# A change to a kernel

A Trainium2 kernel in raw Bass. Each change is traced through the code before it is run; then its result is given, and at the end why.

## The inputs

From the reference program:

~~~python
D_MODEL = 1024
BATCH = 1
SEQ = 256
DEPTH = 2
CTX_LEN = 256
GRID_W = 64
HEAD_DIM = 64
D_MIX = D_MODEL
SSD_WIDTH = 3 * D_MIX // 8
SSD_HEADS = SSD_WIDTH // HEAD_DIM
SSD_GROUPS = 2
SSD_STATE = 64
SSD_CHUNK = 128
HYENA_WIDTH = D_MIX // 4
HYENA_ORDER = 2
HYENA_BANDS = 16
HYENA_POS_DIM = 1 + 2 * HYENA_BANDS
HYENA_FILTER_HIDDEN = 64
MLSTM_WIDTH = D_MIX - SSD_WIDTH - HYENA_WIDTH
MLSTM_HEADS = MLSTM_WIDTH // HEAD_DIM
MLSTM_CHUNK = 128
SHORT_CONV = 3
N_GROUPS = 4
EXPERTS_PER_GROUP = 8
N_EXPERTS = N_GROUPS * EXPERTS_PER_GROUP
TOP_K_IN_GROUP = 2
EXPERT_HIDDEN = 256
N_MOD = 6
EPS = 1e-6
SSD_CONV_CH = SSD_WIDTH + 2 * SSD_GROUPS * SSD_STATE
IN_SIZES = (SSD_WIDTH, SSD_CONV_CH, 2 * SSD_HEADS, (HYENA_ORDER + 1) * HYENA_WIDTH,
            2 * MLSTM_WIDTH, MLSTM_WIDTH, MLSTM_WIDTH, 4 * MLSTM_HEADS)
IN_COLS = sum(IN_SIZES)
kernel_name = 'hybrid_ssd_hyena_mlstm_hmoe_dit'
~~~

The reference program's inputs, by name, type and shape:

~~~text
x: float32 [1, 256, 1024]
c: float32 [1, 1024]
ctx: float32 [1, 256, 1024]
c_ctx: float32 [1024]
w_mod: float32 [2, 1024, 6144]
b_mod: float32 [2, 6144]
norm1_w: float32 [2, 1024]
norm2_w: float32 [2, 1024]
w_in: float32 [2, 1024, 3364]
w_out: float32 [2, 1024, 1024]
ssd_conv_w: float32 [2, 3, 640]
ssd_conv_b: float32 [2, 640]
ssd_dt_bias: float32 [2, 2, 6]
ssd_a_log: float32 [2, 2, 6]
ssd_d: float32 [2, 6]
ssd_norm_w: float32 [2, 384]
hy_conv_w: float32 [2, 3, 768]
hy_conv_b: float32 [2, 768]
hy_pos_w1: float32 [2, 33, 64]
hy_pos_b1: float32 [2, 64]
hy_pos_w2: float32 [2, 64, 64]
hy_pos_b2: float32 [2, 64]
hy_pos_w3: float32 [2, 64, 1024]
hy_freq: float32 [2, 64]
hy_decay: float32 [2, 2, 2, 256]
hy_skip: float32 [2, 2, 256]
ml_conv_w: float32 [2, 3, 768]
ml_conv_b: float32 [2, 768]
ml_gate_b: float32 [2, 2, 2, 6]
ml_norm_w: float32 [2, 384]
grp_router_w: float32 [2, 1024, 4]
grp_router_b: float32 [2, 4]
exp_router_w: float32 [2, 1024, 32]
exp_router_b: float32 [2, 32]
moe_w_gate: float32 [2, 4, 8, 1024, 256]
moe_w_up: float32 [2, 4, 8, 1024, 256]
moe_w_down: float32 [2, 4, 8, 256, 1024]
final_norm_w: float32 [1024]
~~~

## The kernel

This version passes the check below. Parts that the changes do not touch are left out, as marked.

~~~python
from contextlib import ExitStack
import itertools
import concourse.bass as bass
from concourse import mybir
import numpy as np
F32 = mybir.dt.float32
U32 = mybir.dt.uint32
I32 = mybir.dt.int32
BF16 = mybir.dt.bfloat16
ALU = mybir.AluOpType
ACT = mybir.ActivationFunctionType
AX = mybir.AxisListType
# ... lines 13 to 17 left out
NT = 4
GRID_W = 64
# ... lines 20 to 30 left out
EPS = 1e-6
COL_Z, COL_XBC, COL_DT = 0, MIXW, MIXW + SSD_CH
COL_HY = COL_DT + 2 * HEADS
COL_QK = COL_HY + 3 * HYW
COL_V = COL_QK + 2 * MIXW
COL_O = COL_V + MIXW
COL_G = COL_O + MIXW
NEG = -1.0e30
MAGIC = 12582912.0
BANKS = 8
SLOTS = 4
MOE_SLOTS = 8
RELOADED = (6, 7, 0, 1, 2, 3, 4, 5)
ONCE = ((8, 17, 9, 13, 10, 16, 15, 14), (11, 8, 17, 9, 12, 13, 10, 16, 15, 14))
FIRST_ORDER = ((8, 17, 9, 6, 13, 7, 0, 1, 2, 3, 10, 16, 15, 4, 5, 14), (11, 8, 17, 9, 12, 6, 13, 7, 0, 1, 2, 3, 10, 16, 15, 4, 5, 14))
PLACES = 18
MOST_PAIRS = 2 * NT * P
ITEM_ROWS = 64
MORE_ITEMS = (MOST_PAIRS - EXPERTS) // ITEM_ROWS
MOST_BLOCKS = -(-NT * P // ITEM_ROWS)
ITEMS = EXPERTS + MORE_ITEMS
EXTRA = (1, 0)
AHEAD = 3
FILTER_ITEMS = (8, 10, 12, 14, 15, 17)
INPROJ_MODS = 9
LAST_MOD_UNIT = 6
MOD_BUFFER = {0: 0, 1: 1, 3: 0, 4: 1, 2: 0, 5: 1}
NOWHERE = 4096.0
LAST_IN_TAPS = 24
# ... lines 60 to 99 left out
class Tally:
    def __init__(self, at, first):
        self.at, self.first, self.count, self.sems = at, first, {}, {}
# ... lines 103 to 107 left out
    def due(self, name):
        assert self.first or name in self.at, name
        sem, value = self.at.get(name, ("dve_done", 1000))
        return self.sems[sem], value
def build(nc, A, out, at, first):
    tally = Tally(at, first)
    tick, due = tally.tick, tally.due
    with ExitStack() as ctx:
        def sb(name, cols, dt=F32):
            return ctx.enter_context(nc.sbuf_tensor(name, [P, cols], dt))
# ... lines 118 to 120 left out
        pe_done, act_done, dve_done = sem("pe_done"), sem("act_done"), sem("dve_done")
# ... lines 122 to 186 left out
        index = sb("index", 2, U32)
        if not first:
            print("sbuf left", nc.sbuf_bytes_remaining)
        w3 = ktok[:, 0:1024]
        cols, dcb = hyT[:, 1024:1024 + NT * 4 * P], hfilt[:, 2048:2048 + NT * 4 * 3]
# ... lines 192 to 207 left out
        modc_v = modc[:, :].rearrange("p (l m k s) -> p l m k s", l=DEPTH, m=6, s=2)
        ab_v = ab[:, :].rearrange("p (n k s) -> p n k s", n=4, s=2)
        grow_v = grow[:, :].rearrange("p (s d) -> p s d", s=2)
        xbc_v = xbc[:, :].rearrange("p (b n) -> p b n", n=512)
        qk_v = qkT[:, :].rearrange("p (b n) -> p b n", n=512)
        hy_v = hyT[:, :].rearrange("p (b n) -> p b n", n=512)
        z_v = ztok[:, :].rearrange("p (t c) -> p t c", t=NT)
        o_v = otok[:, :].rearrange("p (t c) -> p t c", t=NT)
        va_v = vaug[:, :].rearrange("p (t h c) -> p t h c", t=NT, h=HEADS)
        xtok_v = xtok[:, :].rearrange("p (t c) -> p t c", t=NT)
# ... lines 218 to 224 stand in the diff
        RL16 = hfilt[:, 512:768].bitcast(BF16)
        trio_v = trio16[:, :].rearrange("p (b h) -> p b h", b=4)
        big_v = big[:, :].rearrange("p (r n) -> p r n", n=512)
        U, SP, CUM, EX, ES, ND, MX, RL, RS = (big_v[:, r, :] for r in range(9))
        t1, t2, t3 = (ysum[:, 512 * r:512 * r + 512] for r in range(3))
        xn_v = big[:, 0:4096].rearrange("p (t d) -> p t d", t=NT)
        taps_v = qkT[:, 1024:3072].rearrange("p (t e o c) -> p t e o c", t=2, e=2, o=2)
        tabs_v = [a.rearrange("p (e o c) -> p e o c", e=2, o=2) for a in (hyT[:, 1024:2048], hyT[:, 2048:3072])]
        hid_a, hid_b, hid_c = (ysum[:, 256 * r:256 * r + 256] for r in range(3))
        sc_v = wv[:, :].rearrange("p (u j n) -> p u j n", u=2, j=4)
# ... lines 235 to 290 left out
        def _(sp):
# ... lines 292 to 307 left out
            def parameters(l):
# ... lines 309 to 325 left out
                for d in range(2):
                    for copy in range(3):
                        s0, m0 = 32 * d + 8 * copy, 64 + 32 * d + 8 * copy
                        fetch(g, gcolp[s0:s0 + HEADS, 0:1], A["ssd_dt_bias"][l, d].unsqueeze(1))
                        fetch(g, gcolp[m0:m0 + HEADS, 0:1], A["ml_gate_b"][l, d, 1].unsqueeze(1))
                        fetch(g, gcolp[m0:m0 + HEADS, 1:2], A["ml_gate_b"][l, d, 0].unsqueeze(1))
                        fetch(g, gcolp[s0:s0 + HEADS, 2:3], A["ssd_a_log"][l, d].unsqueeze(1))
# ... lines 333 to 345 left out
            def hidden_parameters(l):
# ... lines 347 to 349 left out
                for c, name in enumerate(("hy_pos_b1", "hy_pos_b2", "hy_freq")):
                    fetch(h, hcol[0:FH, c:c + 1], A[name][l].unsqueeze(1))
# ... lines 352 to 374 left out
            def inproj_weights(l):
                win = A["w_in"][l].rearrange("(p k) n -> p k n", k=KB)
                early = mods_of_inproj(l)
                for name, c0, n in (("hy", COL_HY, 768), ("qk", COL_QK, 768), ("xbc", COL_XBC, 640),
                                    ("v", COL_V, 384), ("z", COL_Z, 384), ("o", COL_O, 384)):
                    for q in range((n + 255) // 256):
# ... lines 381 to 383 left out
                        if (l, name, q) == (0, "hy", 0):
                            parameters(0)
                            router_parameters(0)
                        if (l, name, q) == (0, "hy", 1):
# ... lines 388 to 394 left out
            for l in range(DEPTH):
# ... lines 396 to 421 left out
                def expert(n):
                    name, s, w = ("expert", l, n), places[n], (wgt, wup, wdn)[n % 3]
                    at[("slot", name)] = s
                    src = w[n // 3] if n < 3 * EXPERTS else w[bass.ds(extra, 1)].rearrange("e p n -> (e p) n")
                    if s < MOE_SLOTS:
                        held[s] = name
                    c0 = 0
                    for piece in pieces[s]:
                        c1 = c0 + piece.shape[-1]
                        sp.dma_start(piece, src[:, c0:c1]).then_inc(
# ... lines 432 to 440 stand in the diff
                for q in range(4):
                    weight(("wout", l, q), wo[:, :, 256 * q:256 * q + 256], KB)
# ... lines 443 to 450 stand in the diff
                    elif s == 7:
                        sp.wait_ge(*due(("ml out", l, MIX_ORDER[l][-1])))
                    elif s < SLOTS:
                        sp.wait_ge(*due(("used", held[s])))
                    elif s in (10, 15, 16):
                        sp.wait_ge(*due(("x attended", l, MIX_ORDER[l][-1])))
                    elif s == 14:
                        for u in range(2):
                            sp.wait_ge(*due(("h2 written", l, u)))
                    else:
                        sp.wait_ge(*due(("made", ("h2 rows", l, MIX_ORDER[l][-1], 1))))
                    expert(first.index(s))
# ... lines 463 to 467 left out
                for n in range(len(first), matrices):
                    sp.wait_ge(*due(("used", ("expert", l, behind[n]))))
                    if n == len(first):
# ... lines 471 to 476 left out
                    expert(n)
# ... lines 478 to 507 left out
        def _(pe):
# ... lines 509 to 522 left out
            def busy(b, n):
                for _ in range(n):
                    mm(b[:, 256:512].rearrange("p (a n) -> p a n", a=2), ident[:, :],
                       ident[:, :].unsqueeze(1).broadcast_to([P, 2, P]))
# ... lines 527 to 547 left out
            def filter_step(l, n, parts=range(4)):
# ... lines 549 to 552 left out
                elif n == 1:
# ... lines 554 to 558 left out
                elif n == 2:
# ... lines 560 to 567 left out
                elif n == 3:
# ... lines 569 to 573 left out
                elif n == 4:
# ... lines 575 to 588 left out
            for l in range(DEPTH):
# ... lines 590 to 615 left out
                def input_columns(k, s):
                    b = product(("h1", l, k, s))
                    pe.wait_ge(*due(("xn", l, 1, 2 * s + 1)))
# ... lines 619 to 628 left out
                else:
                    small_columns()
                    blocks = [product(("h1", l, k, 1)) for k in range(KB)]
                    for t in range(2):
# ... lines 633 to 635 left out
                        pe.wait_ge(*due(("xn", l, 1, 2 + t)))
# ... lines 637 to 678 left out
                def token_major(name, tiles, bank=None):
                    pe.wait_ge(*due(("load", (name, l, 0))))
                    pe.wait_ge(*due(("load", (name, l, 1))))
                    for t in tiles:
                        b = product((name, l, t), bank)
                        for q, (c0, c1) in enumerate(((0, 256), (256, 384))):
                            w = slot((name, l, q), KB)
                            for k in range(KB):
                                last = mm(b[:, c0:c1], hT_v[:, k, t * P:(t + 1) * P], w[:, k, 0:c1 - c0],
                                          k == 0, k == KB - 1)
                        used = [("used", (name, l, q)) for q in range(2)] if t == NT - 1 else []
                        last.then_inc(pe_done, made((name, l, t), *used))
                streams = range(0 if l == 0 else 1, 2)
                def hyena_tokens(o):
                    for s in streams:
                        b = product(("hz", l, o, s))
                        pe.wait_ge(*due(("hy z", l, o)))
# ... lines 696 to 706 left out
                def hyena_back(o):
                    if l == 0:
                        pe.wait_ge(*due(("consts_in",)))
                    for c in range(2):
                        b = product(("yt", l, o, c))
                        pe.wait_ge(*due(("yf", l, o)))
                        for s in streams:
                            for r in range(2):
                                for q in range(2):
                                    last = mm(b[:, s * L + r * P:s * L + (r + 1) * P],
                                              zs_v[:, 2 * q + r, s * L + c * P:s * L + (c + 1) * P], inv_v[:, q, r, :],
                                              q == 0, q == 1)
                        last.then_inc(pe_done, made(("yt", l, o, c)))
# ... lines 720 to 732 left out
                def scan_columns(c):
                    b = product(("cols", l, c))
# ... lines 735 to 737 left out
                    last.then_inc(pe_done, made(("cols", l, c)))
# ... lines 739 to 743 left out
                def weights_of(u):
# ... lines 745 to 748 left out
                    def segment_rows(n, bank):
                        b = product(("w", l, u, n), bank)
                        mm(b[:, :], ident16[:, :], mask_v[:, d:d + 1, :].broadcast_to([P, 4, P]), True, False)
                        for i4 in range(4):
                            m, h = (4 * n + i4) // 6, (4 * n + i4) % 6
                            last = mm(b[:, i4 * P:(i4 + 1) * P], trio_v[:, 2 * m + d, h:h + 1].broadcast_to([P, P]), RL16[:, ck],
# ... lines 755 to 767 left out
                for q in range(3):
                    channel_major("hy", 6, q, lambda blk: n0)
# ... lines 770 to 772 left out
                hyena_tokens(0)
                if l:
                    pe.wait_ge(*due(("h1T", l, 0)))
                gate_sums()
                channel_major("qk", 6, 0, lambda blk: n0)
                hyena_spectra(0)
                channel_major("qk", 6, 1, lambda blk: n0 if blk < 3 else 0)
                hyena_back(0)
                channel_major("qk", 6, 2, lambda blk: 0)
                hyena_tokens(1)
                channel_major("xbc", 5, 0, lambda blk: 0)
# ... lines 784 to 792 stand in the diff
                            tokens(n)
                        else:
                            scan_columns(n - NT)
                        if n == 2 * NT - 1:
                            decay_columns()
                            pe.wait_ge(*due(("split", l)))
                            pe.wait_ge(*due(("silu qk", l, 2)))
# ... lines 800 to 810 stand in the diff
                    for blk in range(3):
                        last = nc.tensor.transpose(b[:, blk * P:(blk + 1) * P], ys_v[:, t, blk * P:(blk + 1) * P],
                                                   ident[:, :])
                    last.then_inc(pe_done, made(("yst", l, t)))
                    b = product(("ymt", l, t))
                    pe.wait_ge(*due(("ml out", l, t)))
                    for blk in range(3):
                        last = nc.tensor.transpose(b[:, blk * P:(blk + 1) * P], hs_v[:, t, blk * P:(blk + 1) * P],
                                                   ident[:, :])
                    last.then_inc(pe_done, made(("ymt", l, t)))
                def outputs_of(u):
# ... lines 822 to 864 left out
                for u in range(len(units)):
# ... lines 866 to 870 left out
                    if (l, u) == (1, 0):
                        token_major("v", (2, 3))
                    if (l, u) == (1, 1):
                        tokens(2)
                        tokens(3)
                        token_major("z", (2,))
                    if (l, u) == (1, 2):
                        token_major("z", (3,))
                        token_major("o", (2,))
                    if (l, u) == (1, 3):
                        token_major("o", (3,))
# ... lines 882 to 888 left out
                def gate_rows(n):
                    if (l, n) == (1, 1):
                        b = product(("grow", l, n, 1, 0))
                        pe.wait_ge(*due(("gate bias", l, n)))
                        for q in range(2):
                            last = mm(b[64 * q:64 * q + 64, :], gate_four[:, 0:1].broadcast_to([P, 64]),
# ... lines 895 to 897 left out
                    for s in streams:
                        for q in range(2):
                            b = product(("grow", l, n, s, q))
                            pe.wait_ge(*due(("gate bias", l, n)))
                            mm(b[:, :], gate_four[:, 1 - s:2 - s].broadcast_to([P, P]),
                               modrow(3 * n + 2)[:, 512 * q:512 * q + 512]).then_inc(pe_done, made(("grow", l, n, s, q)))
                order = MIX_ORDER[l]
                def out_quarter(t, half, q, b):
                    pe.wait_ge(*due(("load", ("wout", l, 2 * half + q))))
                    for tile in (t,) if l or t < 2 else order[2:]:
                        pe.wait_ge(*due(("read", ("ymt", l, tile))))
                    pe.wait_ge(*due(("hy z", l, 2)))
# ... lines 910 to 917 left out
                def normed_columns(t):
                    for half in range(2):
# ... lines 920 to 922 left out
                        pe.wait_ge(*due(("xn", l, 2, t)))
# ... lines 924 to 941 left out
                def rank_of(b, t):
                    mm(b[:, 32 * t:32 * t + 32], tri, chosen_v[:, t, :], t == t0, t == t0)
                    return mm(b[:, 32 * t + 32:160].rearrange("p (n e) -> p n e", e=32), ones[:, :],
                              chosen_v[:, t:t + 1, :].broadcast_to([P, NT - t, 32]), t == t0, t == NT - 1)
# ... lines 946 to 948 left out
                for n, t in enumerate(order):
# ... lines 950 to 954 left out
                    elif l == 0:
# ... lines 956 to 961 left out
                    elif l:
# ... lines 963 to 1002 left out
                def gathered(j):
# ... lines 1004 to 1007 left out
                    r0 = j % 4 // 2 * R
                    for k in range(KB):
                        last = nc.tensor.transpose(b[:, k * R:(k + 1) * R], rows_v[r0:r0 + R, j % 2, k * P:(k + 1) * P],
                                                   ident[r0:r0 + R, r0:r0 + R])
                    last.then_inc(pe_done, made(("gathered", l, j)))
                def gate_up(j):
                    keys = [("expert", l, 3 * j + y) for y in range(2)]
# ... lines 1015 to 1032 left out
                def down(j):
                    key = ("expert", l, 3 * j + 2)
# ... lines 1035 to 1044 left out
                for j in range(items_now):
# ... lines 1046 to 1051 left out
                    if l + 1 < DEPTH and j in FILTER_ITEMS[:5]:
                        filter_step(l + 1, FILTER_ITEMS.index(j))
# ... lines 1054 to 1103 left out
        def _(pool):
# ... lines 1105 to 1110 left out
            for l in range(DEPTH):
                t0 = 0 if l == 0 else 2
                for n in range(2):
                    m = 3 * n + 2
                    pool.wait_ge(*due(("modrow", l, 4 * m + 3)))
                    pool.dma_start(modrow(m)[2:3, :], A["b_mod"][l:l + 1, m * D:(m + 1) * D]).then_inc(
                        gate_bias_in[l][n], tick(f"gate_bias{l}{n}_in", ("gate bias", l, n), by=16))
# ... lines 1118 to 1125 left out
                def rows(j):
                    r0 = j % 4 // 2 * R
                    gather(rows_v[r0:r0 + R, j % 2, :], token_of[0:R, j:j + 1]).then_inc(
# ... lines 1129 to 1144 left out
                with pool.If(flag != 0):
# ... lines 1146 to 1151 left out
                    with pool.Fori(0, MORE_ITEMS - EXTRA[l]) as i:
                        pool.wait_ge(more_pe[l], i * MORE_PRODUCTS + 1)
                        nc.gpsimd.tensor_copy(index[:, 0:1], token_of[:, bass.ds(i + EXPERTS + EXTRA[l], 1)])
                        pool.drain()
                        gather(rows_v[0:R, 1, :], index[0:R, 0:1]).then_inc(more_rows_in[l], 16)
                        pool.wait_ge(more_dve[l], i * MORE_DVE[l] + MORE_DVE[l])
                        nc.gpsimd.tensor_copy(index[:, 1:2], pair_of[:, bass.ds(i + EXPERTS + EXTRA[l], 1)])
                        pool.drain()
                        scatter(res_v[:, 0, :], index[:, 1:2]).then_inc(more_rows_out[l], 16)
# ... lines 1161 to 1163 left out
        def _(act):
            step, bank, stage_end = consumer("act", act, "act_done")
            def fn(o, i, f, *names, **k):
                step(nc.scalar.activation(o, i, f, **k), *names)
# ... lines 1168 to 1171 left out
            def mod_rows(l, n):
# ... lines 1173 to 1178 left out
                fn(modrow(n // 4)[:, 256 * (n % 4):256 * (n % 4) + 256], bank(("mod", l, n))[:, 0:256], ACT.Copy,
                   ("read", ("mod", l, n)), ("modrow", l, n))
            def filter_step(l, n):
# ... lines 1182 to 1184 left out
                elif n == 2:
# ... lines 1186 to 1193 left out
            for l in range(DEPTH):
# ... lines 1195 to 1211 left out
                def input_columns(k, s, *names):
                    act.wait_ge(*due(("made", ("h1", l, k, s))))
                    b, o = bank(("h1", l, k, s)), hT_v[:, k, s * L:(s + 1) * L]
                    fn(o, b[:, 0:L], ACT.Identity, ("read", ("h1", l, k, s)), *names,
                       scale=ab_v[:, 0, k, 1 - s:2 - s], bias=ab_v[:, 1, k, 1 - s:2 - s])
# ... lines 1217 to 1228 left out
                else:
                    input_squares(2)
                    input_roots(2, 1)
                    fn(xn_v[:, 2, :], x_v[:, 2, :], ACT.Copy, ("xn", l, 1, 2), scale=small[:, 6:7])
# ... lines 1233 to 1247 left out
                def filter_input(o):
                    for s in streams:
# ... lines 1250 to 1254 left out
                        fn(zt_v[:, :, s * L:(s + 1) * L], b[:, :].rearrange("p (t c) -> p t c", t=2), ACT.Copy,
                           ("read", ("hz", l, o, s)), *names)
                def odd_spectra(o):
                    for q in range(2):
                        act.wait_ge(*due(("made", ("zf", l, o, q, 1))))
                        fn(zs_v[:, 2 * q + 1, n0:512], bank(("zf", l, o, q, 1))[:, n0:512], ACT.Copy,
# ... lines 1261 to 1267 left out
                for blk in range(6):
# ... lines 1269 to 1273 left out
                    if blk == 1:
# ... lines 1275 to 1278 left out
                        fn(t2, t1, ACT.Ln, ("g3", l), bias=1.0)
# ... lines 1280 to 1288 left out
                def v_rows(t):
                    act.wait_ge(*due(("made", ("v", l, t))))
                    b = bank(("v", l, t))
                    fn(va_v[:, t, :, 0:HD], b[:, 0:384].rearrange("p (h c) -> p h c", h=HEADS), ACT.Copy,
                       ("read", ("v", l, t)))
                def scan_rows():
                    act.wait_ge(*due(("g4", l)))
                    fn(EX, U, ACT.Exp)
                    for c in range(NT):
                        fn(ES[:, c * P:(c + 1) * P], RS[:, c * P:(c + 1) * P], ACT.Exp, bias=small[:, 8 + c:9 + c])
                    fn(ND[64:128, :], MX[64:128, :], ACT.Exp, ("rows", l), scale=-1.0)
                def tokens(c):
                    act.wait_ge(*due(("made", ("xtok", l, c))))
                    b = bank(("xtok", l, c))
                    fn(xtok_v[:, c, :], b[:, :], ACT.Copy, ("read", ("xtok", l, c)))
                    act.wait_ge(*due(("made", ("ktok", l, c))))
                    b = bank(("ktok", l, c))
# ... lines 1306 to 1314 stand in the diff
                    for j in range(2):
                        r_ = slice(64 * j, 64 * j + 64)
                        fn(dcb_v[r_], by_row[r_, :, :, 3 * j:3 * j + 3], ACT.Copy, *([("read", ("dcb", l))] if j else []))
                def z_rows(t):
                    act.wait_ge(*due(("made", ("z", l, t))))
                    fn(z_v[:, t, :], bank(("z", l, t))[:, 0:384], ACT.Silu, ("read", ("z", l, t)))
                def o_rows(t):
                    act.wait_ge(*due(("made", ("o", l, t))))
                    fn(o_v[:, t, :], bank(("o", l, t))[:, 0:384], ACT.Sigmoid, ("read", ("o", l, t)))
                units = [(i, d, i if d == 0 else BACK[i]) for i in range(NT) for d in range(2)]
                def segments(u):
                    i, d, c = units[u]
                    if c < t0:
                        return
                    if u >= 2 and units[u - 2][2] >= t0:
                        act.wait_ge(*due(("made", ("mn", l, u - 2))))
                    for n in range(3):
                        act.wait_ge(*due(("made", ("w", l, u, n))))
                        b = bank(("w", l, u, n))
                        for i4 in range(4):
                            m, j, q = (4 * n + i4) // 6, (4 * n + i4) // 3 % 2, (4 * n + i4) % 3
# ... lines 1336 to 1348 stand in the diff
                            tokens(n)
                        else:
                            scan_columns(n - NT)
                        if n == 2 * NT - 1:
                            decay_columns()
                            segments(0)
# ... lines 1355 to 1365 stand in the diff
                       accum_out=mix_stats(t)[:, 6:7])
                def mix_root(t):
                    act.wait_ge(*due(("mix inverse", l, t)))
                    fn(mix_stats(t), mix_stats(t), ACT.Sqrt, ("mix rstd", l, t))
                def mixed(t):
                    for name, row, y0 in (("yst", 68, 0), ("ymt", 71, 5)):
                        act.wait_ge(*due(("made", (name, l, t))))
                        b = bank((name, l, t))
                        for blk in range(3):
                            names = [("read", (name, l, t))] if blk == 2 else []
                            o, i_ = yT_v[:, y0 + blk, t * P:(t + 1) * P], b[:, blk * P:(blk + 1) * P]
                            if l == 0 and t >= 2:
                                r0 = (t - 2) * P // GRID_W
                                o = yT_v[:, y0 + blk, L:2 * L].rearrange("p (w r) -> p r w", r=ROWS)[
                                    :, r0:r0 + P // GRID_W, :]
                                i_ = i_.rearrange("p (r w) -> p r w", w=GRID_W)
                            fn(o, i_, ACT.Copy, *names, scale=pcol[:, row + blk:row + blk + 1])
# ... lines 1383 to 1386 left out
                for u in range(len(units)):
                    if 0 < u < len(units) - 1:
                        segments(u + 1)
                    if (l, u) == (1, 0):
                        v_rows(2)
                        v_rows(3)
# ... lines 1393 to 1413 left out
                def gate_rows(n):
                    if (l, n) == (1, 1):
                        act.wait_ge(*due(("made", ("grow", l, n, 1, 0))))
                        fn(gate_halves, bank(("grow", l, n, 1, 0))[:, :], ACT.Copy, ("read", ("grow", l, n, 1, 0)),
                           ("grow in", l, n, 1))
                        return
                    for s in streams:
                        for q in range(2):
                            act.wait_ge(*due(("made", ("grow", l, n, s, q))))
                            b = bank(("grow", l, n, s, q))
                            fn(gate_v[n][:, s, 512 * q:512 * q + 512], b[:, :], ACT.Copy, ("read", ("grow", l, n, s, q)),
                               ("grow in", l, n, s))
                if l == 0:
# ... lines 1427 to 1433 left out
                    act.wait_ge(*due(("combined", l, len(units) - 1)))
# ... lines 1435 to 1437 left out
                else:
# ... lines 1439 to 1442 left out
                    act.wait_ge(*due(("combined", l, len(units) - 1)))
                    gate_rows(0)
                for t in order:
# ... lines 1446 to 1455 left out
                    for k in range(4):
                        names = [("read", ("h2", l, t, 0)), ("h2T", l, t, "act")] if k == 3 else []
                        fn(hT_v[:, k, t * P:(t + 1) * P], b[:, k * P:(k + 1) * P], ACT.Identity, *names,
                           scale=ab_v[:, 2, k, s:s + 1], bias=ab_v[:, 3, k, s:s + 1])
                    for half in range(2):
                        act.wait_ge(*due(("made", ("h2 rows", l, t, half))))
                        fn(xn_v[:, t, 512 * half:512 * half + 512], bank(("h2 rows", l, t, half))[:, :], ACT.Copy,
# ... lines 1463 to 1471 left out
                def weighted(j):
# ... lines 1473 to 1475 left out
                    fn(res_v[:, j % 2, :], bank(("down", l, j))[:, :], ACT.Copy, ("read", ("down", l, j)),
                       ("result", l, j), scale=weight_of[:, j:j + 1])
                for j in range(items_now):
# ... lines 1479 to 1489 left out
                    if l + 1 < DEPTH and j in (8, 10, 11, 13):
                        filter_step(l + 1, (8, 10, 11, 13).index(j))
# ... lines 1492 to 1508 left out
        def _(dve):
# ... lines 1510 to 1514 left out
            def tt(o, a, b, op, *names):
                step(V.tensor_tensor(o, a, b, op), *names)
# ... lines 1517 to 1520 left out
            MUL, ADD, SUB, MAX, MIN = ALU.mult, ALU.add, ALU.subtract, ALU.max, ALU.min
# ... lines 1522 to 1528 left out
            tt(gate_four[:, :], four[:, :], ident[:, 2:3].broadcast_to([P, 2]), ADD, ("gate four",))
# ... lines 1530 to 1533 left out
            def mod_columns(l, m):
# ... lines 1535 to 1539 left out
                    step(V.tensor_reduce(modc_v[:, l, m, 4 * half:4 * half + 4, :], parts, AX.X, ADD), ("read", name))
                tt(modc_v[:, l, m, :, :], modc_v[:, l, m, :, :],
                   bmod_v[:, l, m, :].unsqueeze(2).broadcast_to([P, KB, 2]), ADD)
# ... lines 1543 to 1556 left out
            def filter_step(l, n, parts=range(2)):
                if n < 2:
# ... lines 1559 to 1570 left out
                    ts(a, a, 3.1415925, -3.1415925, MIN, MAX, ("ranged", l, n))
                    if n:
                        dve.wait_ge(*due((f"taps{l}_in",)))
                        stt(decays, decays, -1.0, decays, MUL, MAX, ("decay", l))
                elif n == 2:
# ... lines 1576 to 1583 left out
                elif n == 3:
# ... lines 1585 to 1589 left out
                elif n == 4:
# ... lines 1591 to 1601 left out
            for l in range(DEPTH):
# ... lines 1603 to 1605 left out
                def modulators(n):
                    stt(ab_v[:, 2 * n, :, :], modc_v[:, l, 3 * n + 1, :, :], 1.0,
                        nw_v[:, n, :].unsqueeze(2).broadcast_to([P, KB, 2]), ADD, MUL)
# ... lines 1609 to 1622 left out
                def normed_input(t):
                    ts(xn_v[:, t, :], x_v[:, t, :], small[:, 4 + t:5 + t], None, MUL, None, ("xn", l, 1, t))
# ... lines 1625 to 1690 left out
                def filtered(o):
                    def filt(k):
                        return hf_v[:, k, o * L:(o + 1) * L].unsqueeze(1).broadcast_to([P, ns, L])
# ... lines 1694 to 1713 left out
                def gated_filter(o):
                    for c in range(2):
                        dve.wait_ge(*due(("made", ("yt", l, o, c))))
                        b = bank(("yt", l, o, c))
                        z = hy_v[:, c, n0:512]
                        ts(ht1[:, n0:512].rearrange("p (s n r) -> p s r n", r=2, n=P),
                           b[:, n0:512].rearrange("p (s r n) -> p s r n", r=2, n=P),
                           small[:, 44 + 2 * o + c:45 + 2 * o + c], None, MUL, None, ("read", ("yt", l, o, c)))
                        stt(ht1[:, n0:512], z, pcol[:, 74 + 2 * o + c:75 + 2 * o + c], ht1[:, n0:512], MUL, ADD)
                        gate = hy_v[:, 2 + 2 * o + c, :]
                        if o == 1 and l == 0:
                            tt(z[:, 0:L], ht1[:, 0:L], gate[:, 0:L], MUL)
                            tt(hy_v[:, c, L:2 * L].rearrange("p (w r) -> p r w", r=ROWS),
                               ht1[:, L:2 * L].rearrange("p (r w) -> p r w", r=ROWS),
                               gate[:, L:2 * L].rearrange("p (r w) -> p r w", r=ROWS), MUL, ("hy z", l, 2))
                        else:
                            tt(z, ht1[:, n0:512], gate[:, n0:512], MUL, ("hy z", l, o + 1))
                for blk in range(6):
                    conv("hy", blk, hy_v, 20, 38, 6, t0 // 2, *([("hy z", l, 0)] if blk == 1 else []))
# ... lines 1733 to 1755 left out
                def softplus_rows():
# ... lines 1757 to 1763 left out
                    stt(SP, sp_in, 0.0, t2, MAX, ADD)
                    stt(t1, SP, -1.0, gcolp[:, 3:4].broadcast_to([P, 512]), MUL, MUL)
# ... lines 1766 to 1774 left out
                def running_maxima():
# ... lines 1776 to 1779 left out
                    step(V.tensor_tensor_scan(MX[64:96, :], t2[64:96, :], RS[64:96, :], 0.0, ADD, MAX))
                    step(V.tensor_tensor_scan(MX[96:128, 255::-1], t2[96:128, 255::-1], RS[96:128, 255::-1], 0.0, ADD, MAX))
                    step(V.tensor_tensor_scan(MX[96:128, 511:255:-1], t2[96:128, 511:255:-1], RS[96:128, 511:255:-1],
                                              MX[96:128, 0:1], ADD, MAX))
# ... lines 1784 to 1802 left out
                gated_filter(0)
# ... lines 1804 to 1807 left out
                running_maxima()
                for blk in range(2):
                    conv("xbc", blk, xbc_v, 0, 15, 5, 0)
                part_after()
                filtered(1)
                scan_exponents()
                for blk in range(2, 5):
                    conv("xbc", blk, xbc_v, 0, 15, 5, t0 // 2 if blk == 4 else 0)
                    if blk > 2:
                        part_after()
# ... lines 1818 to 1824 stand in the diff
                stt(RL16, RL16, tcol[:, 5:6], RL, MUL, ADD, ("split", l))
                dve.wait_ge(*due(("rows", l)))
                last_ex = small[:, 48:52]
                for m in range(2):
                    copy(last_ex[64 * m:64 * m + 32, :], EX[64 * m:64 * m + 32, P - 1::P])
                    copy(last_ex[64 * m + 32:64 * m + 64, :], EX[64 * m + 32:64 * m + 64, 0::P])
                tt(MX.rearrange("p (c r) -> p c r", c=NT), ident[:, :].unsqueeze(1).broadcast_to([P, NT, P]),
                   last_ex.unsqueeze(2).broadcast_to([P, NT, P]), MUL, ("diag", l))
                units = [(i, d, i if d == 0 else BACK[i]) for i in range(NT) for d in range(2)]
                written = set()
                step(V.memset(xde_v[:, :, HD:HD + 1], 0.0))
                def scores(u, m):
                    i, d, c = units[u]
                    if c < t0:
                        return
                    for j in range(2):
                        dve.wait_ge(*due(("made", ("qkcb", l, u, j))))
                        dve.wait_ge(*due(("seg", l, u, m, j)))
                        b, s = bank(("qkcb", l, u, j)), sc_v[:, u % 2, 2 * m + j, :]
                        if m == 0:
                            s3 = s.rearrange("p (i n) -> p i n", i=3)
                            tt(s3, s3, b[:, 384:512].unsqueeze(1).broadcast_to([P, 3, P]), MUL, ("scores", l, u, m))
# ... lines 1847 to 1853 stand in the diff
                    if u:
                        pi, pd, pc = units[u - 1]
                        if pi < NT - 1:
                            dve.wait_ge(*due(("made", ("st", l, u - 1))))
                        elif pc >= t0:
                            dve.wait_ge(*due(("made", ("ys", l, u - 1))))
                    for name in ("v", "xtok"):
                        dve.wait_ge(*due(("read", (name, l, c))))
                    if u == 0:
                        dve.wait_ge(*due(("read", ("cols", l, NT - 1))))
                    x3 = xtok_v[:, c, 0:384].rearrange("p (h c) -> p h c", h=HEADS)
# ... lines 1865 to 1875 left out
                        tt(y, b[:, 0:384], y, ADD, ("read", ("ys", l, u)))
                def skip_rows(c):
                    dve.wait_ge(*due(("read", ("xtok", l, c))))
                    tt(ys_v[:, c, :].rearrange("p (h c) -> p h c", h=HEADS), xtok_v[:, c, 0:384].rearrange("p (h c) -> p h c", h=HEADS),
                       ssdd[:, :].unsqueeze(2).broadcast_to([P, HEADS, HD]), MUL)
                def carried_sums(u):
                    i, d, c = units[u]
                    if c >= t0:
                        if i > 0:
                            y = ys_v[:, c, :]
                            for j in range(2):
# ... lines 1887 to 1893 stand in the diff
                            tt(y3, y3, nds_v[:, :, 0, :, 0:HD], ADD)
                def ml_sums(u):
                    i, d, c = units[u]
                    if c >= t0:
                        dve.wait_ge(*due(("made", ("mn", l, u))))
                        own = bank(("mn", l, u))[:, 0:390].rearrange("p (j q c) -> p j q c", j=2, q=3)
                        sums = nds_v[:, :, 1]
                        if i > 0:
                            tt(sums, own, sums, ADD, ("read", ("mn", l, u)))
                        else:
                            copy(sums, own, ("read", ("mn", l, u)))
# ... lines 1905 to 1911 stand in the diff
                        if ("h", c) in written:
                            tt(sums[:, :, :, 0:HD], sums[:, :, :, 0:HD], den3, MUL)
                            tt(h3, h3, sums[:, :, :, 0:HD], ADD, ("combined", l, u))
                        else:
                            tt(h3, sums[:, :, :, 0:HD], den3, MUL, ("combined", l, u))
                        written.add(("h", c))
                def next_state(u):
                    i, d, c = units[u]
                    if i < NT - 1:
                        dve.wait_ge(*due(("made", ("st", l, u))))
                        b, s = bank(("st", l, u))[:, 0:390], state_v[:, d, :]
                        if i == 0:
                            copy(s, b, ("read", ("st", l, u)), ("state", l, u))
                        else:
                            dve.wait_ge(*due(("read", ("dcb", l))))
                            s4 = s.rearrange("p (m q c) -> p m q c", m=2, q=3)
                            tt(s4, s4, dcb_v[:, c, d:d + 3:2, :].unsqueeze(3).broadcast_to([P, 2, 3, 65]), MUL)
# ... lines 1929 to 1933 left out
                def head_squares(t):
# ... lines 1935 to 1938 left out
                    tt(h3, h3, mu.unsqueeze(2).broadcast_to([P, HEADS, HD]), SUB)
# ... lines 1940 to 1944 left out
                    step(V.reciprocal(mix_stats(t), mix_stats(t)), ("mix inverse", l, t))
                def normed(t):
                    dve.wait_ge(*due(("mix rstd", l, t)))
                    dve.wait_ge(*due(("read", ("o", l, t))))
                    ts(ys_v[:, t, :], ys_v[:, t, :], mix_stats(t)[:, 6:7], None, MUL, None, ("ssd out", l, t))
                    h3 = hs_v[:, t, :].rearrange("p (h c) -> p h c", h=HEADS)
                    tt(h3, h3, mix_stats(t)[:, 0:6].unsqueeze(2).broadcast_to([P, HEADS, HD]), MUL)
                    tt(hs_v[:, t, :], hs_v[:, t, :], o_v[:, t, :], MUL, ("ml out", l, t))
                if l == 0:
                    for c in range(NT):
                        skip_rows(c)
# ... lines 1956 to 1961 stand in the diff
                        gated(3)
                        head_squares(3)
                        mix_inverse(3)
                        normed(3)
                    if u < last_unit:
                        scores(u + 1, 0)
                    ssd_sums(u)
                    if u < last_unit:
                        scores(u + 1, 1)
                    carried_sums(u)
# ... lines 1972 to 2007 left out
                R = ysum[:, 0:144].rearrange("p (t n) -> p t n", t=NT)
# ... lines 2009 to 2014 left out
                m1, m2, den = ysum[:, 1032:1036], ysum[:, 1036:1040], ysum[:, 1040:1044]
# ... lines 2016 to 2025 left out
                def choose(ta, tb):
                    nt = tb - ta
                    w = ysum[:, 1024 + ta:1024 + tb]
                    def pick(vals, n, mx, mask):
                        step(V.tensor_reduce(mx, vals, AX.X, MAX))
                        im = iom[:, 0:n].unsqueeze(1).broadcast_to([P, nt, n])
                        tt(mask, vals, mx.unsqueeze(2).broadcast_to([P, nt, n]), ALU.is_equal)
                        tt(mask, mask, im, MUL)
                        step(V.tensor_reduce(w, mask, AX.X, MIN))
                        tt(mask, im, w.unsqueeze(2).broadcast_to([P, nt, n]), ALU.is_equal)
                    Rg, gm, gmask, E, pen = R[:, ta:tb], gmax[:, ta:tb], area(0, 4, ta, tb), area(16, 32, ta, tb), area(144, 4, ta, tb)
                    pick(Rg[:, :, 0:4], 4, gm, gmask)
                    tt(ge_v[:, ta:tb], Rg[:, :, 0:4], gm.unsqueeze(2).broadcast_to([P, nt, 4]), SUB,
# ... lines 2039 to 2041 left out
                    tt(E4, R4, gmask.unsqueeze(3).broadcast_to([P, nt, N_GROUPS, PER_GROUP]), MUL)
                    tt(E4, E4, pen.unsqueeze(3).broadcast_to([P, nt, N_GROUPS, PER_GROUP]), ADD)
# ... lines 2044 to 2051 left out
                for n, t in enumerate(order):
# ... lines 2053 to 2066 left out
                    ts(xn_v[:, t, :], x_v[:, t, :], small[:, 4 + t:5 + t], None, MUL, None, ("xn", l, 2, t))
# ... lines 2068 to 2092 left out
                ts(more, more, BLOCK_MAGIC, 0.0, SUB, MAX)
# ... lines 2094 to 2096 left out
                stt(item, blk, 1.0 / ITEM_ROWS, base.unsqueeze(1).broadcast_to([P, nt, 32]), MUL, ADD)
                stt(item, blk, 0.5, item, ALU.is_gt, MUL)
                tt(item, item, items[:, 0:32].unsqueeze(1).broadcast_to([P, nt, 32]), ADD)
                for val, to in ((rank, slot_v2), (item, item_v2)):
                    tt(both, val.unsqueeze(1).broadcast_to([P, 2, nt, 32]), masks[:, :, t0:, :], MUL)
                    step(V.tensor_reduce(to[:, :, t0:], both, AX.X, ADD))
                def wide(a, n, width):
                    return a[:, n].unsqueeze(2).broadcast_to([P, nt, width])
                def hot(y):
                    return slice(y * NT + t0, y * NT + NT)
                for y in range(2):
                    tt(slot_hot[:, hot(y), :], iota.unsqueeze(1).broadcast_to([P, nt, P]), wide(slot_of, hot(y), P), ALU.is_equal)
                    tt(item_hot[:, hot(y), 0, :], items.unsqueeze(1).broadcast_to([P, nt, ITEMS]), wide(item_of, hot(y), ITEMS),
# ... lines 2110 to 2113 left out
                stt(den[:, t0:], e2[:, t0:], 1.0, gsum[:, t0:], ADD, MUL)
                step(V.reciprocal(den[:, t0:], den[:, t0:]))
                tt(m2[:, t0:], den[:, t0:], e2[:, t0:], MUL)
                for y, share in enumerate((den, m2)):
# ... lines 2118 to 2124 left out
                tt(pair_of[:, 0:ITEMS], pair, pair_no[:, 2 * NT:2 * NT + 1].broadcast_to([P, ITEMS]), ADD, ("pair table", l))
# ... lines 2126 to 2130 left out
                numbers = iota[:, 0:MORE_ITEMS].unsqueeze(2).broadcast_to([P, MORE_ITEMS, 32])
                def over(a):
                    return a.unsqueeze(1).broadcast_to([P, MORE_ITEMS, 32])
# ... lines 2134 to 2136 left out
                def more_table():
# ... lines 2138 to 2142 left out
                    ts(upto[:, 31:32], upto[:, 31:32], -1.0 * EXTRA[l], 0.0, ADD, MAX)
# ... lines 2144 to 2163 left out
                for j in range(items_now):
# ... lines 2165 to 2181 left out
                    if l + 1 < DEPTH and j in FILTER_ITEMS[:5]:
                        filter_step(l + 1, FILTER_ITEMS.index(j))
# ... lines 2184 to 2217 left out
def constants():
# ... lines 2219 to 2241 left out
    for d in range(2):
        for h in range(HEADS):
            for j0, copy in itertools.product((0, 64), (0, 8, 16)):
                gsel[j0 + 6 * d + h, 0, 32 * d + h + copy] = 1.0
                row = 64 + 32 * d + HEAD_ORDER.index(h) + copy
# ... lines 2247 to 2259 left out
def kernel(**inputs):
# ... lines 2261 to 2266 left out
    for first in (True, False):
        nc = _bacc.Bacc("TRN2", target_bir_lowering=False, num_devices=1)
        args = {n: nc.dram_tensor(f"in_{n}", a.shape, mybir.dt.from_np(a.dtype), kind="ExternalInput").ap()
                for n, a in arrays.items()}
        res = nc.dram_tensor("out_0", (1, L, D), F32, kind="ExternalOutput").ap()
        build(nc, args, res, at, first)
    r = _run(nc, [{f"in_{n}": a for n, a in arrays.items()}], core_ids=[0])
    return r.results[0]["out_0"]
~~~

## The check

Each version is built for the chip and then run in the instruction-level simulator with its race detector on. The run must end, and the outputs must be finite and agree with the reference within bounds. A version can fail by a data race, a semaphore race, a deadlock, NaN or inf, wrong values, a read of memory that it has not written, or a refusal by the build. The simulator fills memory that was never written with NaN and refuses most reads of bytes that still belong to an earlier tile.

## Change 1, to the kernel above

~~~diff
--- before.py
+++ after.py
@@ -218,7 +218,7 @@
         ktok_v = ktok[:, :].rearrange("p (t c) -> p t c", t=NT)
         ys_v = ysum[:, :].rearrange("p (t c) -> p t c", t=NT)
         hs_v = hsum[:, :].rearrange("p (t c) -> p t c", t=NT)
-        cols_v = cols[:, :].rearrange("p (c q r) -> p c q r", c=NT, q=4)
+        cols_in = [a.rearrange("p (c q r) -> p c q r", c=NT, q=4) for a in (cols, x[:, 0:2048])]
         dcb_v = dcb[:, :].rearrange("p (c k q) -> p c k q", c=NT, k=4)
         hf_v = hfilt[:, :].rearrange("p (b n) -> p b n", n=512)
         state_v = state[:, :].rearrange("p (d n) -> p d n", d=2)
@@ -432,9 +432,6 @@
                             slot_in[s], tick(f"slot{s}_in", *([("load", name)] if c1 == 2048 else []), by=16))
                         c0 = c1
                 first = RELOADED + ONCE[l]
-                if l:
-                    sp.wait_ge(*due(("xn", l, 1, 1)))
-                    expert(first.index(11))
                 for part in mods_during(l)[INPROJ_MODS:]:
                     modulation(*part)
                 wo = A["w_out"][l].rearrange("(k p) n -> p k n", p=P)
@@ -443,8 +440,8 @@
                 sp.wait_ge(*due(("hy z", l, 2)))
                 for name, dst in (("tri", tri), ("iota", iota), ("items", items), ("pair_no", pair_no)):
                     fetch(f"route{l}_in", dst, A["const_" + name])
-                for s in FIRST_ORDER[l][1 if l else 0:]:
-                    if s in (8, 9, 12, 17):
+                for s in FIRST_ORDER[l]:
+                    if s in (8, 9, 11, 12, 17):
                         sp.wait_ge(*due(("made", ("mn", l, 2 * NT - 1))))
                     elif s in (6, 13):
                         sp.wait_ge(*due(("gated", l, MIX_ORDER[l][-1])))
@@ -784,9 +781,9 @@
                 hyena_spectra(1)
                 channel_major("xbc", 5, 1, lambda blk: 0)
                 channel_major("xbc", 5, 2, lambda blk: n0)
-                token_major("v", range(2))
-                hyena_back(1)
                 if l == 0:
+                    token_major("v", range(2))
+                    hyena_back(1)
                     token_major("v", range(2, NT))
                     for n in range(2 * NT):
                         if n < NT:
@@ -800,11 +797,14 @@
                             weights_of(0)
                         token_major("zo"[n // NT], (n % NT,), 6 if n == 2 * NT - 1 else None)
                 else:
+                    token_major("v", (0,))
                     for c in range(2):
                         tokens(c)
                     for c in range(NT):
                         scan_columns(c)
                     decay_columns()
+                    token_major("v", (1,))
+                    hyena_back(1)
                 def mixed(t):
                     b = product(("yst", l, t))
                     pe.wait_ge(*due(("ssd out", l, t)))
@@ -1306,9 +1306,10 @@
                     fn(ktok_v[:, c, :], b[:, 0:384], ACT.Copy, ("read", ("ktok", l, c)))
                 def scan_columns(c):
                     act.wait_ge(*due(("made", ("cols", l, c))))
-                    act.wait_ge(*due(("hy z", l, 2)))
+                    if l == 0:
+                        act.wait_ge(*due(("hy z", l, 2)))
                     b = bank(("cols", l, c))
-                    fn(cols_v[:, c, :, :], b[:, :], ACT.Copy, ("read", ("cols", l, c)))
+                    fn(cols_in[l][:, c, :, :], b[:, :], ACT.Copy, ("read", ("cols", l, c)))
                 def decay_columns():
                     act.wait_ge(*due(("made", ("dcb", l))))
                     by_row = bank(("dcb", l))[:, :].rearrange("p (c k r) -> p c k r", c=NT, k=4)
@@ -1336,13 +1337,11 @@
                             h = 3 * j + q
                             names = ([("read", ("w", l, u, n))] if i4 == 3 else []) + ([("seg", l, u, m, j)] if q == 2 else [])
                             fn(sc_v[:, u % 2, 2 * m + j, q * P:(q + 1) * P], b[:, i4 * P:(i4 + 1) * P], ACT.Exp,
-                               *names, bias=cols_v[:, c, 3, 64 * m + 32 * d + h:64 * m + 32 * d + h + 1])
+                               *names, bias=cols_in[l][:, c, 3, 64 * m + 32 * d + h:64 * m + 32 * d + h + 1])
                 part_after()
                 scan_rows()
-                for t in range(2):
-                    v_rows(t)
                 if l == 0:
-                    for t in range(2, NT):
+                    for t in range(NT):
                         v_rows(t)
                     for n in range(2 * NT):
                         if n < NT:
@@ -1355,11 +1354,13 @@
                             segments(1)
                         (z_rows, o_rows)[n // NT](n % NT)
                 else:
+                    v_rows(0)
                     for c in range(2):
                         tokens(c)
                     for c in range(NT):
                         scan_columns(c)
                     decay_columns()
+                    v_rows(1)
                 def gated_squares(t):
                     act.wait_ge(*due(("gated", l, t)))
                     fn(squares, ys_v[:, t, :], ACT.Square, ("ssq", l, t), scale=(HD / MIXW) ** 0.5,
@@ -1818,7 +1819,8 @@
                 for blk in range(3, 6):
                     dve.wait_ge(*due(("silu qk", l, blk)))
                     ts(qk_v[:, blk, :], qk_v[:, blk, :], HD ** -0.5, None, MUL, None, ("k done", l))
-                gated_filter(1)
+                if l == 0:
+                    gated_filter(1)
                 copy(RL16, RL)
                 stt(RL, RL16, tcol[:, 4:5], RL, MUL, ADD)
                 copy(RL16, RL)
@@ -1847,7 +1849,7 @@
                         else:
                             tt(s, s, b[:, 0:384], MUL, ("read", ("qkcb", l, u, j)), ("scores", l, u, m))
                 def col(c, kind, r0, n, width, step_=1):
-                    return cols_v[:, c, kind, r0:r0 + n * step_ - (step_ - 1):step_].unsqueeze(2).broadcast_to(
+                    return cols_in[l][:, c, kind, r0:r0 + n * step_ - (step_ - 1):step_].unsqueeze(2).broadcast_to(
                         [P, n, width])
                 def prep(u):
                     i, d, c = units[u]
@@ -1887,7 +1889,7 @@
                                 dve.wait_ge(*due(("made", ("carried", l, u, j))))
                                 b = bank(("carried", l, u, j))[:, 0:390].rearrange("p (m q c) -> p m q c", m=2, q=3)
                                 r0 = 32 * d + 3 * j
-                                growth = cols_v[:, c, 0, :].rearrange("p (m r) -> p m r", m=2)[:, :, r0:r0 + 3]
+                                growth = cols_in[l][:, c, 0, :].rearrange("p (m r) -> p m r", m=2)[:, :, r0:r0 + 3]
                                 tt(nds_v[:, j], b, growth.unsqueeze(3).broadcast_to([P, 2, 3, 65]), MUL,
                                    ("read", ("carried", l, u, j)))
                             y3 = y.rearrange("p (j q c) -> p j q c", j=2, q=3)
@@ -1905,7 +1907,7 @@
                         den = small[:, 54:60]
                         den_v = den.rearrange("p (j q) -> p j q", j=2)
                         stt(den_v, sums[:, :, :, 64], -1.0, sums[:, :, :, 64], MUL, MAX)
-                        tt(den, den, cols_v[:, c, 2, 64 + 32 * d:70 + 32 * d], MAX)
+                        tt(den, den, cols_in[l][:, c, 2, 64 + 32 * d:70 + 32 * d], MAX)
                         step(V.reciprocal(den, den))
                         den3 = den_v.unsqueeze(3).broadcast_to([P, 2, 3, HD])
                         h3 = hs_v[:, c, :].rearrange("p (q j c) -> p j q c", j=2, q=3)
@@ -1956,6 +1958,8 @@
                 scores(0, 0)
                 scores(0, 1)
                 prep(0)
+                if l:
+                    gated_filter(1)
                 last_unit = len(units) - 1
                 for u in range(len(units)):
                     if l and u == last_unit:
~~~

### Trace

1. Hunks in order.
 - `cols_v` becomes `cols_in`, two views: `cols` (`hyT[:, 1024:3072]`) for layer 0, `x[:, 0:2048]` for layer 1.
 - SP: the early load for place 11 in layer 1, behind `("xn", l, 1, 1)`, is removed.
 - SP: place 11 joins the loop over all of `FIRST_ORDER[l]`, in the group that waits for `("made", ("mn", l, 2 * NT - 1))`.
 - PE: layer 1 issues v(0), tokens, scan columns, decay columns, v(1), then `hyena_back(1)`. Layer 0 keeps its order.
 - ACT: `scan_columns` drops its `hy z` wait in layer 1 and writes `cols_in[l]`; the `segments` bias reads `cols_in[l]`; `v_rows` is reordered to match PE.
 - DVE: `gated_filter(1)` moves after `prep(0)` in layer 1; `col`, `growth` and the `den` maximum read `cols_in[l]`.

2. The views. 4 chunks × 4 kinds × 128 = 2048 columns, which equals the width of `x[:, 0:2048]`. Layer 0 indexes `cols` as before. In layer 1 chunk c starts at column 512c of x and kind q at 128q within it. All offsets are inside the slice, and the operands are fp32 in SBUF, so ACT and DVE may use them.

3. Who owns x columns 0 to 2047 in layer 1? `x_v[:, t, :]` with 1024 columns a tile makes these tiles 0 and 1. `normed_input` and its ACT counterpart read x tiles to produce `xn`. Layer 1 has `t0 = 2` and its streams are `range(1, 2)`, so the printed later work on x concerns tiles 2 and 3. Does ACT's first write come after the norm reads of tiles 0 and 1? It follows `("made", ("cols", l, c))`. PE makes that after products built from normed columns, and those were behind `("xn", ...)` waits. The wait lines for stream 0 in layer 1 are partly left out, but the data dependence runs that way. Nothing printed contradicts the write.

4. Removed `hy z` wait in layer 1. It protected `hyT` blocks 2 to 5 from being overwritten while `gated_filter(1)` still read `hy_v[:, 2 + 2 * o + c, :]`, that is blocks 4 and 5. With the destination in x, those gates stay intact, so dropping the wait is sound and the later `gated_filter(1)` still finds its gates.

5. Deadlock by the reordering? DVE: `copy(RL16, RL)` ..., `("split", l)`, wait `rows`, `diag`, `scores(0, 0)`, `scores(0, 1)`, `prep(0)`, then `gated_filter(1)`, which waits for `("made", ("yt", l, 1, c))`. Unit 0 is (0, 0, 0), so `c < t0` and `scores` returns. `prep(0)` needs `("read", ("v", l, 0))`, the xtok read of chunk 0 and `("read", ("cols", l, 3))`. ACT gives these in the order v_rows(0), tokens 0 and 1, scan columns 0 to 3, which is PE's order. PE then does decay columns, v(1) and `hyena_back(1)`, which waits for `("yf", l, 1)`, from DVE's earlier spectra stage. None of these PE steps waits for `gated_filter(1)` in a printed line. No cycle closes. SP's `hy z` wait for layer 1 now comes later, but it stands before route constants, which are used after the units.

6. `hyena_back(1)` now runs after `tokens(0)` and `tokens(1)`, so ACT writes xtok and ktok while `zs_v` still has to be read. Do `zs_v` or `ht1` alias those buffers? Their definitions are in left-out lines, so this stays undecided.

7. Place 11: which bytes does its load write? `pieces` is left out. The old line was `sp.wait_ge(*due(("xn", l, 1, 1)))` followed by `expert(first.index(11))`, in layer 1 only. That event says the norm of x tile 1 is finished, and place 11 appears only in `ONCE[1]`. A matrix fills 2048 columns (`if c1 == 2048`), exactly x tiles 0 and 1, which die at that event only in the last layer. The diff itself, moving cols into this region and delaying place 11, agrees. So place 11 is taken to be `x[:, 0:2048]`.

8. Is the new wait late enough? `FIRST_ORDER[1]` begins with 11. So SP runs `sp.wait_ge(*due(("made", ("mn", 1, 7))))` and then `expert(first.index(11))`, whose printed body goes from the piece loop straight to `sp.dma_start(piece, ...)` with no further wait. The event is PE's completion of product mn for unit 7.

9. Who reads cols in layer 1 last? The `segments` biases and `prep` feed the unit products and come before mn of unit 7. `ml_sums(7)` does not. It begins `dve.wait_ge(*due(("made", ("mn", l, u))))`, the same event SP waits for, combines `own` into `sums`, takes the absolute value into `den_v`, and then runs `tt(den, den, cols_in[l][:, c, 2, 64 + 32 * d:70 + 32 * d], MAX)`.

10. Is unit 7 active? `units[7] = (3, 1, BACK[3])`. The value of `BACK` is left out, but ACT in layer 1 waits for `("combined", l, len(units) - 1)`, which is ticked only inside `if c >= t0`. So `c >= 2`. With the backward scan taking 255 down to 0, then 511 down to 256, chunk 2 comes last. The read is then at x columns 2·512 + 2·128 + 96 = 1376 to 1381, inside 0 to 2047.

11. Does anything order that read before the DMA? SP and DVE are both released by the same PE increment. SP's earlier waits (`hy z` of layer 1, released after `prep(0)`, and the `wout` slots) lie before DVE's unit loop or concern weights already used by PE. None of them follows `ml_sums(7)`. The Trainium skill (the architecture page) says engines run in parallel and synchronise only through semaphores, and its DMA page says any wait sits on the issuing sequencer before dispatch. The DMA's write and DVE's read of columns 1376 to 1381 are therefore unordered.

12. Could the layer 0 arrangement hide a guard? There `cols` lies in `hyT`, and place 11 is not in `FIRST_ORDER[0]`, so nothing carries over. An event after the read exists, `("combined", l, 7)`, as does `("gated", ...)`, which places 6 and 13 use; place 11 uses neither.

13. The growth read in `carried_sums(7)`, kind 0 of the same chunk, waits only for the carried products. SP does not wait for `("read", ("carried", ...))`, so it may be exposed as well; the PE order of carried and mn is left out.

14. Weighing. The reordering, the view sizes and the dropped `hy z` wait hold on the printed lines, apart from the unseen aliases. The load of place 11 into x against the `den` read in layer 1's last unit is unordered on every schedule, since both follow the same PE event. A race detector should report it even if DVE's short read would win in time; wrong denominators would be only a later consequence. The remaining doubt is that the bytes of place 11 are inferred. The forecast is a data race.

Verdict before the run: it fails with a data race (chance of passing: 8 in 100).

### Result

The version failed with a data race.

~~~text
RaceCondition: Single-core race (core 0)
WRITE(x) without proper synchronization with prior op READ(x) which is DVE instruction #967, but this WRITE is only synchronized with DVE instructions through #965. The current op is SDMA packets on HWDGE queue of SP (qSPDynamicHW) engines 0,1,2,3,4,5,6,7,8,9,10,11,12,13,14,15 (#310 on engine 0).
Prior Instruction I-12021 : DVE TensorTensor wait:S[dve_done]>=968 out=[dt.float32@small_set+54:[[64, 128], [1, 6]]] in=[dt.float32@small_set+54:[[64, 128], [1, 6]], dt.float32@x_set+1856:[[4096, 128], [1, 6]]] op=AluOpType.max  update:S[dve_done]++1
Current Instruction I-616 :  SP DMACopy wait:S[pe_done]>=535 out=[dt.float32@x_set:[[4096, 128], [1, 2048]]] in=[dt.float32@in_moe_w_down_set+8912896:[[2048, 128], [1, 2048]]] queue=qSPDynamicHW mode=Copy oob_is_err=True cce_op=AluOpType.bypass single_packet=False ant_dge_precooked=True  update:S[slot11_in]+=16
~~~

## Trying a fix

Steps 8 to 11 found it: DVE #967 is the `den` maximum, SP's `pe_done>=535` the mn wait. Column 1856 = 3·512 + 2·128 + 64, so the reported read is unit 6's, not unit 7's. Place 11 needs `("combined", l, 7)`, which follows both reads.

~~~diff
--- before.py
+++ after.py
@@ -442,5 +442,7 @@
                     fetch(f"route{l}_in", dst, A["const_" + name])
                 for s in FIRST_ORDER[l]:
-                    if s in (8, 9, 11, 12, 17):
+                    if s == 11:
+                        sp.wait_ge(*due(("combined", l, 2 * NT - 1)))
+                    elif s in (8, 9, 12, 17):
                         sp.wait_ge(*due(("made", ("mn", l, 2 * NT - 1))))
                     elif s in (6, 13):
~~~

The new event is ticked by DVE after the `den` maxima of units 6 and 7, and the carried terms feed the same sums, so every printed cols read precedes the load. ACT already waits for this name, so it exists. SP holds the later places back slightly, but they serve the experts, so a deadlock is unlikely. A hidden alias of `zs_v` or `ht1` remains the main doubt. Chance of passing: 87 in 100.

The patched version passed the check.

The run confirms that `("combined", l, 2 * NT - 1)` orders place 11's load after the reported read; it was in the simulator, not on a chip. The patch cures the fault and keeps the change whole. It gives up some overlap: place 11 stands first in `FIRST_ORDER[1]`, so places 8, 17, 9 and 12 also wait behind that DVE event. The printed `expert(first.index(s))` shows that the later places hold expert weights; that no wait closes a cycle through them rests partly on left-out lines.

## Why change 1 failed

A PE event covers a DVE read only if PE first waited, directly or through another engine, for something ordered after that read, and unit 7's `mn` does not wait so for DVE's `den` maxima of units 6 and 7. In the earlier kernel the columns lay in `hyT`, away from x, and the old `xn` wait sufficed for x. By the Trainium skill's overview, unsynced access to one memory is a real hazard, so a chip could get wrong denominators.

The trace in hindsight. Step 8 with steps 9 and 11 decided it. One thing was missed: of the `den` reads, steps 9 to 11 and 14 follow only "the `den` read in layer 1's last unit", while unit 6's read is unordered with the load as well. Step 10's 1376 recounts rightly for unit 7 if `BACK[3]` is 2, which is not printed; that read would be exposed too. Step 7 inferred the destination from left-out `pieces`; the message's write to `x_set` with 2048 columns confirms it. Step 13's doubt is open in the message; the new wait likely covers that read, since its products enter the sums that `ml_sums(7)` uses. Step 6's aliases stay undecided on the printed lines, though the patched version passed.

To carry over. When a buffer's bytes are lent to a new resident, check that the next DMA into them waits for events ordered after the last reads on every engine that reads them, here DVE's. The event may come from another engine, but a PE product that is not ordered after the read does not serve.
